# A change to a kernel

A Trainium2 kernel in Tile for eight cores. Each change is traced through the code before it is run; then its result is given, and at the end why.

## The inputs

From the reference program:

~~~python
D_MODEL = 1024
BATCH = 1
SEQ = 512
DEPTH = 2
N_EVEN = (DEPTH + 1) // 2
N_ODD = DEPTH // 2
ALPHA = (2 * DEPTH) ** 0.25
BETA = (8 * DEPTH) ** -0.25
LN_EPS = 1e-5
MLSTM_HEADS = 4
RET_HEADS = 4
HEAD_DIM = D_MODEL // 8
MLSTM_W = MLSTM_HEADS * HEAD_DIM
RET_W = RET_HEADS * HEAD_DIM
CHUNK = 128
CONV_WIDTH = 4
IN0_SPLITS = (MLSTM_W, 2 * MLSTM_W, 3 * MLSTM_W, 4 * MLSTM_W,
              4 * MLSTM_W + MLSTM_HEADS, 4 * MLSTM_W + 2 * MLSTM_HEADS,
              4 * MLSTM_W + 2 * MLSTM_HEADS + RET_W,
              4 * MLSTM_W + 2 * MLSTM_HEADS + 2 * RET_W,
              4 * MLSTM_W + 2 * MLSTM_HEADS + 3 * RET_W)
IN0_COLS = 4 * MLSTM_W + 2 * MLSTM_HEADS + 4 * RET_W
DIL_HEADS = 8
DIL_DH = D_MODEL // 16
DIL_W = DIL_HEADS * DIL_DH
DIL_CONFIGS = ((128, 1), (512, 4), (2048, 16))
IN1_COLS = len(DIL_CONFIGS) * 3 * DIL_W
N_EXPERTS = 32
N_GROUPS = 4
EXPERTS_PER_GROUP = N_EXPERTS // N_GROUPS
TOP_K = 2
D_EXPERT = D_MODEL // 4
MOE_BLOCK = 128
def setup_float32(seed: int = 0) -> dict:
    key = jax.random.key(0)
    ks = jax.random.split(key, 18)
    f32 = jnp.float32
    def nrm(k, shape, scale):
        return jax.random.normal(k, shape, f32) * scale
    return {
        "x": nrm(ks[0], (BATCH, SEQ, D_MODEL), 1.0),
        "w_in_even": nrm(ks[1], (N_EVEN, D_MODEL, IN0_COLS), D_MODEL ** -0.5),
        "i_bias": nrm(ks[2], (N_EVEN, MLSTM_HEADS), 0.1),
        "f_bias": jnp.linspace(3.0, 6.0, MLSTM_HEADS)[None] + nrm(ks[3], (N_EVEN, MLSTM_HEADS), 0.1),
        "conv_w": nrm(ks[4], (N_EVEN, CONV_WIDTH, 2 * MLSTM_W), CONV_WIDTH ** -0.5),
        "conv_b": nrm(ks[5], (N_EVEN, 2 * MLSTM_W), 0.02),
        "mlstm_norm_g": 1.0 + nrm(ks[6], (N_EVEN, MLSTM_W), 0.02),
        "ret_norm_g": 1.0 + nrm(ks[7], (N_EVEN, RET_W), 0.02),
        "w_out_even": nrm(ks[8], (N_EVEN, MLSTM_W + RET_W, D_MODEL), (MLSTM_W + RET_W) ** -0.5 * BETA),
        "w_in_odd": nrm(ks[9], (N_ODD, D_MODEL, IN1_COLS), D_MODEL ** -0.5),
        "w_out_odd": nrm(ks[10], (N_ODD, DIL_W, D_MODEL), DIL_W ** -0.5 * BETA),
        "router_w": nrm(ks[11], (D_MODEL, N_EXPERTS), D_MODEL ** -0.5),
        "router_bias": nrm(ks[12], (N_EXPERTS,), 0.01),
        "w_gate": nrm(ks[13], (DEPTH, N_EXPERTS, D_MODEL, D_EXPERT), D_MODEL ** -0.5),
        "w_up": nrm(ks[14], (DEPTH, N_EXPERTS, D_MODEL, D_EXPERT), D_MODEL ** -0.5),
        "w_down": nrm(ks[15], (DEPTH, N_EXPERTS, D_EXPERT, D_MODEL), D_EXPERT ** -0.5 * BETA),
        "ln_g": 1.0 + nrm(ks[16], (DEPTH, 2, D_MODEL), 0.02),
        "ln_b": nrm(ks[17], (DEPTH, 2, D_MODEL), 0.02),
    }
def setup_float32(seed=0):
    import zlib
    import numpy as np
    out = dict(_drawn_inputs(seed))
    spreads = {}
    factors = {'i_bias': 200.0, 'conv_b': 3.12, 'ret_norm_g': 3.468}
    for name, (base, spread) in spreads.items():
        noise = np.random.default_rng([zlib.crc32(name.encode()), seed]).standard_normal(out[name].shape)
        drawn = base * np.exp(spread * noise) if base else spread * noise
        out[name] = __import__('jax').numpy.asarray(drawn.astype(out[name].dtype))
    for name, factor in factors.items():
        out[name] = (out[name] * factor).astype(out[name].dtype)
    return out
def setup_inputs():
    return {k: jnp.asarray(v).astype(jnp.bfloat16) for k, v in setup_float32(0).items()}
~~~

## The kernel

This version passes the check below. Parts that the changes do not touch are left out, as marked.

~~~python
import math
import numpy as np
import ml_dtypes
from concourse import mybir
import concourse.bass as bass
AF = mybir.ActivationFunctionType
ALU = mybir.AluOpType
BF = mybir.dt.bfloat16
FR = mybir.dt.float32r
I32 = mybir.dt.int32
F32 = mybir.dt.float32
GRP = [list(range(8))]
ALPHA = 4 ** 0.25
EPS = 1e-5
BIG = 1e30
DBG = None
def input_shard_spec():
    c = ("core_a", "core_b", "hbm")
    return {
        "w_gate": (None, c, None, None),
        "w_up": (None, c, None, None),
        "w_down": (None, c, None, None),
    }
def _const_tables():
    p = np.arange(128)
    idn = np.eye(128, dtype=np.float32)
    mbig = np.where(p[:, None] <= p[None, :], 0.0, BIG).astype(np.float32)
    iota = np.tile(p[None, :], (128, 1)).astype(np.float32)
# ... lines 29 to 32 left out
    NEG = -BIG
# ... lines 34 to 45 left out
    io256 = np.tile(np.arange(256)[None, :], (128, 1)).astype(np.float32)
    mm = np.concatenate([iota + 1, es.reshape(128, 256), bt, bo, t64, io256], axis=1)
    cb = np.concatenate([idn, mbig, tri_, mm, a0, a12, b0, b12], axis=1)
# ... lines 49 to 52 left out
        lg = math.log1p(-(2.0 ** (-5.0 - (c % 4))))
# ... lines 54 to 63 left out
        sl = 2.0 ** (-(c + 1)) * 8.0
# ... lines 65 to 69 left out
def kernel(tc, ins, outs):
    nc = tc.nc
    v, s, g, pe, sy = nc.vector, nc.scalar, nc.gpsimd, nc.tensor, nc.sync
    out = outs[0]
    cbn, pcn, ctn, crn = _const_tables()
    cb_d = nc.inline_tensor(cbn, name="cbtab")
# ... lines 76 to 80 left out
    with st:
        W = st.enter_context(tc.sbuf_pool(name="wts", bufs=1))
        A = st.enter_context(tc.sbuf_pool(name="act", bufs=1))
        l0 = contextlib.ExitStack()
        L = l0.enter_context(tc.sbuf_pool(name="l0", bufs=1))
        PS = st.enter_context(tc.psum_pool(name="ps", bufs=1))
        def ps(name, dt=F32, tag="ps"):
            return PS.tile([128, 512 if dt == F32 else 1024], dt, name=name, tag=tag, bufs=6 if tag == "ps" else 2)
        def dump(t, n=None):
            shp = list(t.shape)
            tot = 1
            for q in shp:
                tot *= q
            b = A.tile(shp, BF, name="dbgt", tag="big", bufs=2)
            v.tensor_copy(b[:], t)
            nf = tot // shp[0]
            dst = out[0, :, :].flatten()[0:tot].rearrange("(p f) -> p f", p=shp[0])
            bb = b[:]
            if len(shp) == 3:
                bb = bb.rearrange("p a b -> p (a b)")
            sy.dma_start(out=dst, in_=bb)
# ... lines 102 to 105 left out
        wrm = W.tile([128, 512], BF, name="wrm")
        v.memset(wrm[:], 0.0)
        def warm(n):
            wp = ps("warm")
            for _ in range(n):
                pe.matmul(wp[:], wrm[:, 0:128], wrm[:], start=True, stop=True)
        xsa = L.tile([128, 4, 1024], BF, name="xs", tag="xs")
        xs = [xsa[:, j, :] for j in range(4)]
        x = ins["x"]
        cb = W.tile([128, 2368], BF, name="cb")
        we = ins["w_in_even"]
        wif = L.tile([128, 8, 2], BF, name="wif")
        wvo = L.tile([128, 8, 256], BF, name="wvo")
        wqk = L.tile([128, 8, 256], BF, name="wqk")
        def wcol(off, n):
            return we[0, :, bass.ds(off, n)].rearrange("(k p) f -> p k f", p=128)
        ct = W.tile([128, 8], F32, name="ct")
        cwt = W.tile([128, 4, 2], BF, name="cwt")
        cbt = W.tile([1, 2, 128], BF, name="cbt")
        ifb = W.tile([128, 2], BF, name="ifb")
        ng = W.tile([128, 2], BF, name="ng")
        sy.dma_start(out=xs[0], in_=x[0, 0:128, :])
        s.dma_start(out=cb[:, 0:384], in_=cb_d[:, 0:384])
        s.dma_start(out=xs[1], in_=x[0, 128:256, :])
        sy.dma_start(out=xs[2], in_=x[0, 256:384, :])
        s.dma_start(out=xs[3], in_=x[0, 384:512, :])
        sy.dma_start(out=wif[:, :, 0:1], in_=wcol(h4 + 2048, 1))
        sy.dma_start(out=wif[:, :, 1:2], in_=wcol(h4 + 2052, 1))
# ... lines 134 to 139 left out
        sy.dma_start(out=wqk[:, :, 0:128], in_=wcol(hbase, 128))
        sy.dma_start(out=wqk[:, :, 128:256], in_=wcol(hbase + 512, 128))
        sy.dma_start(out=wvo[:, :, 0:128], in_=wcol(hbase + 1024, 128))
        sy.dma_start(out=wvo[:, :, 128:256], in_=wcol(hbase + 1536, 128))
# ... lines 144 to 146 left out
        pc = W.tile([128, 3], F32, name="pc")
        g.dma_start(out=pc[:], in_=pc_d[:, :])
        wo = W.tile([128, 8, 1024], BF, name="wo", tag="wo")
        xr = W.tile([128, 512], BF, name="xr")
        lg = W.tile([128, 4, 512], BF, name="lg")
        lb = W.tile([128, 4, 512], BF, name="lb")
        for h in range(2):
            sy.dma_start(out=xr[64 * h:64 * h + 64, :], in_=x[0, bass.ds(pid * 64, 64), 512 * h:512 * h + 512])
        for q in range(4):
            sy.dma_start(out=wo[:, q * 2:q * 2 + 2, :], in_=ins["w_out_even"][0, q * 256:q * 256 + 256, :].rearrange("(k p) f -> p k f", p=128))
        def load_ln(i0, i1):
            for h in range(2):
                for t_, d_ in ((lg, "ln_g"), (lb, "ln_b")):
                    sy.dma_start(out=t_[64 * h:64 * h + 64, i0:i1, :],
                                 in_=ins[d_][:, :, 512 * h:512 * h + 512].rearrange("a b f -> (a b) f")[i0:i1].partition_broadcast(64))
        load_ln(0, 1)
        rw = W.tile([128, 8, 32], BF, name="rw")
        sy.dma_start(out=rw[:], in_=ins["router_w"][:, :].rearrange("(k p) e -> p k e", p=128))
        lbT = W.tile([128, 2, 8], BF, name="lbT")
        for l in range(2):
            sy.dma_start(out=lbT[:, l, :], in_=ins["ln_b"][l, 0, :].rearrange("(k p) -> p k", p=128))
        rb = W.tile([64, 32], BF, name="rb")
        sy.dma_start(out=rb[:], in_=ins["router_bias"][:].rearrange("(o e) -> o e", o=1).partition_broadcast(64))
        def alloc_moe(P, l):
            return (P.tile([128, 4, 8, 256], BF, name=f"wg{l}"), P.tile([128, 4, 8, 256], BF, name=f"wu{l}"),
                    P.tile([128, 8, 1024], BF, name=f"wd{l}"))
        def gate(dst, src):
            g.tensor_copy(dst, src)
        def load_gu(l, e):
            wg, wu, _ = mw[l]
            sy.dma_start(out=wg[:, e], in_=ins["w_gate"][l, e].rearrange("(k p) f -> p k f", p=128))
            sy.dma_start(out=wu[:, e], in_=ins["w_up"][l, e].rearrange("(k p) f -> p k f", p=128))
        def load_d(l, e):
            sy.dma_start(out=mw[l][2][:, 2 * e:2 * e + 2, :], in_=ins["w_down"][l, e].rearrange("(k p) f -> p k f", p=128))
        mw = [alloc_moe(W, 0)]
        load_gu(0, 0)
        load_gu(0, 1)
        idn = cb[:, 0:128]
        mbig = cb[:, 128:256]
        trib = cb[:, 256:384]
        iota = cb[:, 384:512]
        esum = cb[:, 512:768].rearrange("p (j t) -> p j t", j=4)
        btri = cb[:, 768:896]
        bone = cb[:, 896:1024]
        tr64 = cb[0:64, 1024:1088]
        io256 = cb[:, 1088:1344]
        mA0, mA12, mB0, mB12 = (cb[:, 1344 + 256 * i:1600 + 256 * i] for i in range(4))
        cA, cNA, c2A, cLG, cHN, cTS, cTB = (ct[:, i:i + 1] for i in range(7))
        idrt = W.tile([128, 128], FR, name="idr")
        v.tensor_copy(idrt[:], idn)
        idr = idrt[:]
        pmft = W.tile([128, 128], FR, name="pmf")
# ... lines 199 to 202 left out
        npmt = W.tile([128, 128], FR, name="npm")
        v.tensor_scalar(npmt[:], pmf, -1.0, None, ALU.mult)
        npm = npmt[:]
        rwr = W.tile([128, 8, 32], FR, name="rwr")
        g.tensor_copy(rwr[:], rw[:])
        rb2 = W.tile([64, 32], F32, name="rb2")
        g.tensor_scalar(rb2[:], rb[:], 2.0, None, ALU.mult)
        brw = []
        onesb = W.tile([128, 128], BF, name="onesb")
        g.memset(onesb[:], 1.0)
        zrow = W.tile([1, 512], BF, name="zrow")
        g.memset(zrow[:], 0.0)
        chalf = W.tile([128, 4], F32, name="chalf")
        g.memset(chalf[:], -0.5)
        warm(8)
        xT = L.tile([128, 8, 512], BF, name="xT")
# ... lines 219 to 227 left out
        cw = L.tile([128, 4, 2], F32, name="cw")
        v.tensor_scalar(cw[:], cwt[:], cA, None, ALU.mult)
        v.tensor_scalar(cw[:, 3, :], cw[:, 3, :], cNA, None, ALU.add)
        cbr = L.tile([1, 2, 128], BF, name="cbr")
        v.tensor_scalar(cbr[:], cbt[:], cA[0:1], None, ALU.mult)
        dgs = []
        for q in range(2):
            dg = L.tile([128, 4, 128], FR, name=f"dg{q}", tag=f"dg{q}")
# ... lines 236 to 238 left out
        gif = L.tile([128, 4, 2], F32, name="gif")
        v.tensor_tensor(gif[:], gp_[:, 0:8].rearrange("p (j c) -> p j c", j=4), ifb[:].unsqueeze(1).to_broadcast([128, 4, 2]), op=ALU.add)
        ff = gif[:, :, 1]
        ab = L.tile([128, 4], F32, name="ab")
# ... lines 243 to 245 left out
        ii = L.tile([128, 4], F32, name="ii")
        g.tensor_scalar(ii[:], gif[:, :, 0], cA, None, ALU.mult)
        lf = L.tile([128, 4], F32, name="lf")
        v.scalar_tensor_tensor(lf[:], ff, 0.0, ab[:], ALU.min, ALU.subtract)
        v.tensor_scalar(lf[:], lf[:], cA, cLG, ALU.mult, ALU.add)
        lh = L.tile([128, 3, 4], BF, name="lh")
        lr = L.tile([128, 4], F32, name="lr")
# ... lines 253 to 257 left out
        def proj(q):
            p_ = ps("qk")
            for k in range(8):
                pe.matmul(p_[:], wqk[:, k, q * 128:(q + 1) * 128], xT[:, k, :], start=k == 0, stop=k == 7)
            pad = L.tile([128, 515], FR, name=f"pad{q}")
            g.memset(pad[:, 0:3].bitcast(F32), 0.0)
            s.copy(pad[:, 3:], p_[:])
            pads.append(pad)
        proj(0)
        fps = ps("fps", tag="acc")
        for t_ in range(3):
# ... lines 269 to 271 left out
        ub = L.tile([128, 4], BF, name="ub")
        v.tensor_tensor(ub[:], ii[:], fps[:, 0:4], op=ALU.subtract)
        u = L.tile([128, 4], F32, name="u")
# ... lines 275 to 279 left out
        Mrow = L.tile([1, 512], BF, name="Mrow")
        v.tensor_tensor_scan(Mrow[:], ur[0:1, :], zrow[:], 0.0, ALU.max, ALU.max)
        def conv(q):
            z = ps("z")
            pe.matmul(z[:], cbr[:, q, :], onesb[0:1, 0:1].to_broadcast([1, 512]), start=True, stop=False)
            for j in range(4):
                pe.matmul(z[:], dgs[q][:, j, :], pads[q][:, j:j + 512], start=False, stop=j == 3)
            sg = L.tile([128, 512], F32, name=f"sg{q}", tag=f"sg{q}")
            s.activation(sg[:], z[:], AF.Tanh, scale=cTS, bias=cTB)
            r_ = L.tile([128, 512], FR, name=f"qkT{q}")
            v.scalar_tensor_tensor(r_[:], sg[:], 1.0, z[:], ALU.add, ALU.mult)
            return r_
# ... lines 292 to 297 left out
        Dt = [L.tile([128, 512 - 128 * j], F32, name=f"D{j}") for j in range(4)]
# ... lines 299 to 303 left out
        vaug = L.tile([128, 4, 129], FR, name="vaug")
# ... lines 305 to 310 left out
        Pall = L.tile([128, 1280], FR, name="Pall", tag="xs")
        for j in range(4):
# ... lines 313 to 315 left out
            P_ = Pall[:, sum(512 - 128 * i for i in range(j)):][:, 0:n]
            v.tensor_tensor(P_, sp[:, 0:n], Dt[j][:], op=ALU.mult)
            Pt.append(P_)
        th = L.tile([128, 4, 128], F32, name="th", tag="dg0")
        pre = L.tile([128, 4, 128], F32, name="pre", tag="dg1")
        t3 = L.tile([128, 4, 128], F32, name="t3")
# ... lines 322 to 330 left out
        Fs = L.tile([128, 4], F32, name="Fs")
        v.tensor_copy(Fs[:], fps[:, 0:4])
        fm = L.tile([128, 4], F32, name="fm")
        v.tensor_tensor(fm[:], Fs[:], mc[:, 0:4], op=ALU.add)
        fmr = L.tile([128, 4], F32, name="fmr")
        g.tensor_scalar(fmr[:], fm[:], cNA, None, ALU.mult)
        einv = L.tile([128, 4], F32, name="einv")
        s.activation(einv[:], fm[:], AF.Exp, scale=-1.0)
        e1 = L.tile([128, 4], F32, name="e1")
        s.activation(e1[:], fmr[:], AF.Exp)
        g.tensor_scalar(e1[:], e1[:], cHN, None, ALU.mult)
        nga = L.tile([128, 2], F32, name="nga")
# ... lines 343 to 345 left out
        hs = L.tile([128, 4, 128], F32, name="hs", tag="sg0")
        den = L.tile([128, 4], F32, name="den")
        bst = L.tile([128, 4, 6], F32, name="bst")
        mv = L.tile([128, 4, 2], F32, name="mv")
        rr = L.tile([128, 4], F32, name="rr")
# ... lines 351 to 369 left out
        rs4 = L.tile([128, 4], F32, name="rs4")
# ... lines 371 to 374 left out
        cn = L.tile([128, 4], F32, name="cn")
        an = L.tile([128, 4], F32, name="an")
        bn = L.tile([128, 4], F32, name="bn")
# ... lines 378 to 380 left out
        yb = L.tile([128, 4, 128], FR, name="yb", tag="sg1")
        yp = ps("yp")
        yT = A.tile([128, 8, 64], BF, name="yT")
# ... lines 384 to 390 left out
        for l in range(2):
# ... lines 392 to 394 left out
            br_ = W.tile([64, 32], F32, name=f"brw{l}")
            v.tensor_copy(br_[:], bp[0:64, 0:32])
            brw.append(br_[:])
        def xchg(o_ap, i_ap, **kw):
            with tc.collective(replica_groups=GRP, shared_outs=[o_ap], sems=1) as cc:
                inc = cc.remote_dma_broadcast_einops(o_ap, i_ap, remote_sem=cc.sems[0], **kw)
                cc.wait_inc(cc.sems[0], inc, acquire=[o_ap])
        ry = A.tile([128, 8, 64], BF, name="ry")
        xchg(ry[:], yT[:], rearrange="R p S t -> S p R t")
        zp = ps("zp")
        for k in range(8):
            for h in range(2):
                pe.matmul(zp[64 * h:64 * h + 64, :], ry[:, k, :], wo[:, k, 512 * h:512 * h + 512], start=k == 0, stop=k == 7)
        l0.close()
        M = st.enter_context(tc.sbuf_pool(name="m1", bufs=1))
        wi1 = M.tile([128, 8, 9, 64], BF, name="wi1")
        mw.append(alloc_moe(M, 1))
        gate(mw[0][0][0:1, 2:4, 0, 0:1], ry[0:1, 0:2, 0:1])
        gate(mw[0][1][0:1, 2:4, 0, 0:1], ry[0:1, 0:2, 0:1])
        for t_ in (lg, lb):
            for h in range(2):
                gate(t_[64 * h:64 * h + 1, 1, 0:1], ry[64 * h:64 * h + 1, 0, 0:1])
        load_gu(0, 2)
        load_gu(0, 3)
        load_ln(1, 4)
        def loads_b(dep):
            gate(mw[0][2][0:1, ::2, 0:1], dep[0:1, 0:4, 0:1])
            gate(cb[0:1, 1344:1345], dep[0:1, 0, 0:1])
            gate(wi1[0:1, :, 0, 0:1], dep[0:1, 0, 0:8].unsqueeze(2))
            for e in range(4):
                load_d(0, e)
            sy.dma_start(out=cb[:, 1344:], in_=cb_d[:, 1344:])
            for k in range(8):
                sy.dma_start(out=wi1[:, k], in_=ins["w_in_odd"][0, 128 * k:128 * k + 128, :].rearrange("p (m f) -> p m f", m=9)[:, :, bass.ds(pid * 64, 64)])
        def loads_c(dep):
            for q in range(2):
                gate(mw[1][q][0:1, 0, 0, 0:1], dep[0:1, 0, 0, 0:1])
            load_gu(1, 0)
        def loads_d(dep):
            for q in range(2):
                gate(mw[1][q][0:1, 1:4, 0, 0:1], dep[0:1, 0:3, 0:1])
            gate(mw[1][2][0:1, ::2, 0:1], dep[0:1, 0:4, 0:1])
            for e in range(1, 4):
                load_gu(1, e)
            for e in range(4):
                load_d(1, e)
        def ln_stats(zps, res, i, nm):
            z_ = A.tile([128, 512], F32, name=f"lnz{nm}", tag="lnz", bufs=1)
            mom = A.tile([128, 2, 2], F32, name=f"lnm{nm}", tag="lnm", bufs=2)
            junk = A.tile([128, 512], BF, name=f"lnh{nm}", tag="lnh", bufs=2)
            for c in range(2):
                cs = slice(256 * c, 256 * c + 256)
                v.scalar_tensor_tensor(z_[:, cs], res[:, cs], ALPHA, zps[:, cs], ALU.mult, ALU.add, accum_out=mom[:, c, 0:1])
                s.activation(junk[:, cs], z_[:, cs], AF.Square, accum_out=mom[:, c, 1:2])
            return z_, mom, junk
        def layernorm(zps, res, i, nm):
            z_, mom, hb = ln_stats(zps, res, i, nm)
            momr = A.tile([128, 2, 2], FR, name=f"lno{nm}", tag="lno", bufs=2)
            v.tensor_copy(momr[:], mom[:])
            mp = ps("mp")
            for c in range(2):
                pe.matmul(mp[:, 0:2], pmf, momr[:, c, :], start=c == 0, stop=c == 1)
            for c in range(2):
                pe.matmul(mp[:, 2:4], npm, momr[:, c, :], start=c == 0, stop=c == 1)
            me = A.tile([128, 4], F32, name=f"lne{nm}", tag="lne", bufs=2)
            v.tensor_copy(me[:], mp[:, 0:4])
            va = A.tile([128, 1], F32, name=f"lnv{nm}", tag="lnv", bufs=2)
            v.scalar_tensor_tensor(va[:], me[:, 2:3], me[:, 0:1], me[:, 1:2], ALU.mult, ALU.add)
            v.tensor_scalar(va[:], va[:], EPS, None, ALU.add)
            g.tensor_tensor(va[:], va[:], chalf[:, 0:1], op=ALU.pow)
            y1 = A.tile([128, 512], FR, name=f"lny{nm}", tag="lny", bufs=1)
            v.scalar_tensor_tensor(y1[:], z_[:], me[:, 0:1], lg[:, i, :], ALU.subtract, ALU.mult)
            v.scalar_tensor_tensor(hb[:], y1[:], va[:], lb[:, i, :], ALU.mult, ALU.add)
            return hb, y1, va
        def resid(y1, va, i, nm):
            hf = A.tile([128, 512], F32, name=f"lnr{nm}", tag="lnr", bufs=1)
            v.scalar_tensor_tensor(hf[:], y1[:], va[:], lb[:, i, :], ALU.mult, ALU.add)
            return hf
        def own_T(hb, nm):
            tp = ps("hT", BF)
            for b in range(4):
                pe.transpose(tp[:, b * 128:(b + 1) * 128], hb[:, b * 128:(b + 1) * 128], idn)
            hT = A.tile([128, 512], BF, name=f"hT{nm}", tag="hTr")
            s.copy(hT[:], tp[:, 0:512])
            return hT
        def moe(hb, y1, va, l):
            nm = f"m{l}"
            T = lambda n, sh, dt=F32: A.tile(sh, dt, name=f"{n}{nm}", tag=f"T{n}")
            wg, wu, wd = mw[l]
            hbg = A.tile([128, 4, 1024], BF, name="hbg", tag="big", bufs=2)
            with tc.collective(replica_groups=GRP, shared_outs=[hbg[:]], sems=1) as cc:
                inc = 0
                for h in range(2):
                    inc += cc.remote_dma_broadcast_einops(
                        hbg[:, :, 512 * h:512 * h + 512],
                        hb[64 * h:64 * h + 64, :].rearrange_multi_partition("(p j) c -> p j c", p=16),
                        remote_sem=cc.sems[0], repeat="R p j c -> S (R p) j c")
                cc.wait_inc(cc.sems[0], inc, acquire=[hbg[:]])
            if l == 0:
                loads_b(hbg)
            tpr = ps("hTr")
            for b in range(4):
                pe.matmul(tpr[:, b * 128:(b + 1) * 128], y1[:, b * 128:(b + 1) * 128], idr, start=True, stop=True)
            hT = A.tile([128, 512], FR, name=f"hTr{nm}", tag="hTr")
            s.copy(hT[:], tpr[:])
# ... lines 500 to 566 left out
            xt = T("xt", [128, 4])
            v.tensor_scalar(xt[:], pr[:, 0:4], 16.5, 112.0, ALU.is_gt, ALU.mult)
            v.scalar_tensor_tensor(xw[:, :, 4], pr[:, 0:4], pc[:, 0:1], xt[:], ALU.add, ALU.add)
            v.tensor_copy(xw[:, :, 0:4], wsl)
            si = ps("si")
# ... lines 572 to 578 left out
                for ee in range(2):
                    v.tensor_copy(sw[64 * ee:64 * ee + 64, b, 1:2], si[64 * ee:64 * ee + 64, 8 * b + 2 * b + ee:8 * b + 2 * b + ee + 1])
                v.tensor_scalar(selx[:, b, :], io256, sw[:, b, 0:1], sw[:, b, 1:2], ALU.is_equal, ALU.mult)
            at = [T(f"at{b}", [128, 2, 2, 64], BF) for b in range(2)]
            for b in range(2):
                gu = ps("gu")
                for half, w_ in enumerate((wg, wu)):
                    for ee in range(2):
                        for fc in range(2):
                            o_ = half * 256 + ee * 128 + fc * 64
                            for k in range(8):
                                pe.matmul(gu[:, o_:o_ + 64], w_[:, 2 * b + ee, k, fc * 128:fc * 128 + 128], xse[:, k, 64 * (2 * b + ee):64 * (2 * b + ee) + 64], start=k == 0, stop=k == 7)
                sl = A.tile([128, 256], BF, name="sl", tag="sl", bufs=2)
                s.activation(sl[:], gu[:, 0:256], AF.Silu)
                v.tensor_tensor(at[b][:].rearrange("p e f c -> p (e f c)"), sl[:], gu[:, 256:512], op=ALU.mult)
            ys_ = T("ys", [128, 2, 1024], BF)
            ys = [ys_[:, b] for b in range(2)]
            for b in range(2):
                yps = [ps(f"yp{c}", tag="acc") for c in range(2)]
                for c in range(2):
                    for fc in range(2):
                        for ee in range(2):
                            pe.matmul(yps[c][64 * ee:64 * ee + 64, :], at[b][:, ee, fc, :], wd[:, 2 * (2 * b + ee) + fc, :].rearrange("p (h c j) -> p c h j", h=2, c=2)[:, c], start=fc == 0, stop=fc == 1)
                s.copy(ys[b][:, 0:512], yps[0][:])
                v.tensor_copy(ys[b][:, 512:1024], yps[1][:])
            zz = ps("zz", tag="acc")
            xo_ = A.tile([128, 2, 2, 2, 256], BF, name="xo", tag="half", bufs=4)
            ro_ = A.tile([128, 2, 2, 2, 256], BF, name="ro", tag="half", bufs=4)
            xo, ro = [xo_[:, c] for c in range(2)], [ro_[:, c] for c in range(2)]
            for c in range(2):
                for q in range(2):
                    xp = ps("xp")
                    for b in range(2):
                        pe.matmul(xp[:], selx[:, b, 128 * q:128 * q + 128], ys[b][:, 512 * c:512 * c + 512], start=b == 0, stop=b == 1)
                    (s.copy if q else v.tensor_copy)(xo[c][:, q].rearrange("p h j -> p (h j)"), xp[:])
            for c in range(2):
                xchg(ro[c], xo[c], rearrange="R (S p) q h c -> S (R p) q h c")
                for q in range(2):
                    for h in range(2):
                        pe.matmul(zz[64 * h:64 * h + 64, 256 * c:256 * c + 256], cmb[:, q, :], ro[c][:, q, h, :], start=q == 0, stop=q == 1)
            m32 = T("m32", [128, 4, 32], BF)
            v.tensor_scalar(m32[:], wga[:], 0.0, None, ALU.is_gt)
            ma = T("ma", [128, 4, 8], BF)
            v.tensor_reduce(ma[:], wga[:].rearrange("p j (c e) -> p j c e", c=8), mybir.AxisListType.X, ALU.max)
            v.tensor_scalar(ma[:], ma[:], 0.0, None, ALU.is_gt)
            ec = ps("ec")
            for j in range(4):
                pe.matmul(ec[:, 0:32], onesb[:], m32[:, j, :], start=j == 0, stop=j == 3)
            for j in range(4):
                pe.matmul(ec[:, 64:72], bone, ma[:, j, :], start=j == 0, stop=j == 3)
            e2 = T("e2", [128, 2])
            v.tensor_reduce(e2[:, 0:1], ec[:, 0:32], mybir.AxisListType.X, ALU.max)
            v.tensor_reduce(e2[:, 1:2], ec[:, 64:72], mybir.AxisListType.X, ALU.max)
            ef = T("ef", [128, 2], BF)
            v.tensor_scalar(ef[:, 0:1], e2[:, 0:1], 64.5, None, ALU.is_gt)
            v.tensor_scalar(ef[:, 1:2], e2[:, 1:2], 32.5, None, ALU.is_gt)
            fl = ps("fl")
            pe.matmul(fl[0:1, 0:2], onesb[:, 0:1], ef[:], start=True, stop=True)
            cntf = T("cntf", [1, 1])
            v.tensor_reduce(cntf[:], fl[0:1, 0:2], mybir.AxisListType.X, ALU.add)
            cnt = T("cnt", [1, 1], I32)
            v.tensor_copy(cnt[:], cntf[:])
            def dense():
                po = T("po", [128, 4])
                pq = ps("pq")
                pe.matmul(pq[:, 0:4], trib, mk[:, :, 4], start=True, stop=False)
                for j in range(1, 4):
                    pe.matmul(pq[:, j:4], onesb[:], mk[:, 0:4 - j, 4], start=False, stop=j == 3)
                v.tensor_tensor(po[:], pq[:, 0:4], mk[:, :, 4], op=ALU.mult)
                wgt = T("wgt", [128, 4, 4], BF)
                v.tensor_copy(wgt[:], wsl)
                pout = [A.tile([128, 4, 2, 256], BF, name=f"pout{c}", tag="half", bufs=4) for c in range(2)]
                U = lambda n, t, sh, dt=BF: A.tile(sh, dt, name=f"{n}{nm}", tag=f"T{t}")
                for b in range(4):
                    fsel = U("fsel", "sel", [128, 4, 128])
                    for j in range(4):
                        if b:
                            v.tensor_scalar(xt[:, 0:1], po[:, j:j + 1], -128.0 * b, None, ALU.add)
                        else:
                            v.tensor_copy(xt[:, 0:1], po[:, j:j + 1])
                        v.tensor_scalar(fsel[:, j, :], iota, xt[:, 0:1], None, ALU.is_equal)
                    stp = ps("stp", BF)
                    for j in range(4):
                        pe.transpose(stp[:, j * 128:(j + 1) * 128], fsel[:, j, :], idn)
                    selT = U("selT", "selx", [128, 4, 128])
                    s.copy(selT[:].rearrange("p a b -> p (a b)"), stp[:, 0:512])
                    fx = U("fx", "xse", [128, 8, 128])
                    for q in range(2):
                        gp = ps("gp")
                        for k in range(4):
                            for j in range(4):
                                pe.matmul(gp[:, k * 128:(k + 1) * 128], hbg[:, j, (q * 4 + k) * 128:(q * 4 + k + 1) * 128], fsel[:, j, :], start=j == 0, stop=j == 3)
                        (s.copy if q else v.tensor_copy)(fx[:, q * 4:q * 4 + 4, :].rearrange("p a b -> p (a b)"), gp[:])
                    wbp = ps("wbp")
                    for e in range(4):
                        for j in range(4):
                            pe.matmul(wbp[:, e * 128:(e + 1) * 128], wgt[:, j, e:e + 1].to_broadcast([128, 128]), fsel[:, j, :], start=j == 0, stop=j == 3)
                    wbs = U("wbs", "at0x", [128, 4, 1, 128])
                    s.copy(wbs[:].rearrange("p a o b -> p (a o b)"), wbp[:])
                    fyy = U("fyy", "ys", [128, 2, 1024])
                    fat = fyy[:, 0, :].rearrange("p (f c) -> p f c", f=8)
                    for e in range(4):
                        gu = ps("gu")
                        for half, w_ in enumerate((wg, wu)):
                            for fc in range(2):
                                o_ = half * 256 + fc * 128
                                for k in range(8):
                                    pe.matmul(gu[:, o_:o_ + 128], w_[:, e, k, fc * 128:fc * 128 + 128], fx[:, k, :], start=k == 0, stop=k == 7)
                        sl = A.tile([128, 256], BF, name="sl", tag="sl", bufs=2)
                        s.activation(sl[:], gu[:, 0:256], AF.Silu)
                        v.tensor_tensor(sl[:], sl[:], gu[:, 256:512], op=ALU.mult)
                        v.tensor_tensor(fat[:, 2 * e:2 * e + 2, :], sl[:].rearrange("p (a b) -> p a b", a=2), wbs[:, e, :, :].to_broadcast([128, 2, 128]), op=ALU.mult)
                    fys = fyy[:, 1, :]
                    for c in range(2):
                        yd = ps("yd")
                        for f in range(8):
                            pe.matmul(yd[:], fat[:, f, :], wd[:, f, :].rearrange("p (h c j) -> p c h j", h=2, c=2)[:, c], start=f == 0, stop=f == 7)
                        s.copy(fys[:, 512 * c:512 * c + 512], yd[:])
                    for c in range(2):
                        for j in range(4):
                            sp_ = ps("scat")
                            pe.matmul(sp_[:], selT[:, j, :], fys[:, 512 * c:512 * c + 512], start=True, stop=True)
                            dst = pout[c][:, j, :, :].rearrange("p h j -> p (h j)")
                            if b:
                                v.tensor_tensor(dst, dst, sp_[:], op=ALU.add)
                            else:
                                v.tensor_copy(dst, sp_[:])
                rp = [A.tile([128, 4, 2, 256], BF, name=f"rp{c}", tag="half", bufs=4) for c in range(2)]
                for c in range(2):
                    xchg(rp[c][:], pout[c][:], rearrange="R (S p) j h c -> S (R p) j h c")
                    for h in range(2):
                        for j in range(4):
                            pe.matmul(zz[64 * h:64 * h + 64, 256 * c:256 * c + 256], esum[:, j, :], rp[c][:, j, h, :], start=j == 0, stop=j == 3)
            rv = nc.values_load(cnt[:], min_val=0, max_val=512)
            with tc.If(rv > 0):
                dense()
            if l == 0:
                loads_c(ro[0])
            return zz
        def odd(hb):
            wo1 = W.tile([64, 8, 1024], BF, name="wo1", tag="wo")
            sy.dma_start(out=wo1[:], in_=ins["w_out_odd"][0].rearrange("(k p) f -> p k f", p=64))
            qk1 = A.tile([66, 6, 512], BF, name="qk1", tag="Tys")
            sy.dma_start(out=qk1[64:66, :, :], in_=cr_d[bass.ds(pid, 1), :, :, :].rearrange("o a b t -> (o a) b t"))
            hT = own_T(hb, "odd")
            hg = A.tile([128, 8, 512], BF, name="hg", tag="big", bufs=2)
            xchg(hg[:], hT[:], repeat="R p c -> S p R c")
            loads_d(hg)
            kch = [(b, h) for h in range(2) for b in range(4)]
            def hsl(k, toks=None):
                h, b = k // 4, k % 4
                return hg[:, :, b * 128 + h * 64:b * 128 + h * 64 + 64]
            for c in range(3):
                p_ = ps("qk1")
                for k in range(8):
                    pe.matmul(p_[:], wi1[:, k, 3 * c:3 * c + 2, :].rearrange("p a b -> p (a b)"), hsl(k), start=k == 0, stop=k == 7)
                s.copy(qk1[0:64, c, :], p_[0:64, :])
                v.tensor_copy(qk1[0:64, 3 + c, :], p_[64:128, :])
            vA = A.tile([128, 3, 4, 65], BF, name="vA", tag="Tsel")
            g.memset(vA[:, :, :, 64:65], 1.0)
            hgc = A.tile([128, 8, 512], BF, name="hgc", tag="big", bufs=2)
# ... lines 740 to 750 left out
            mx = A.tile([128, 8], F32, name="mx")
# ... lines 752 to 771 left out
            mxb = A.tile([128, 8], BF, name="mxb")
# ... lines 773 to 776 left out
            nm0 = A.tile([1, 512], F32, name="nm0")
            s.copy(nm0[:], mr[0][0:1, :])
            nM = A.tile([1, 512], BF, name="nM")
            v.tensor_tensor(nM[:].rearrange("o (a r) -> o a r", r=4), nm0[:].rearrange("o (a r) -> o a r", r=4), mr[1][0:1, :].rearrange("o (r a) -> o a r", r=4), op=ALU.min)
            PT0 = A.tile([128, 4, 4, 128], BF, name="PT0", tag="half", bufs=4)
            g.memset(PT0[:], 0.0)
            PT1 = A.tile([128, 4, 256], BF, name="PT1", tag="half", bufs=4)
# ... lines 784 to 811 left out
            dr = A.tile([128, 4, 1], F32, name="dr")
            v.tensor_copy(dr[:], opv[:, :, 64:65])
            v.reciprocal(dr[:], dr[:])
            yq = A.tile([128, 4, 64], BF, name="yq", tag="sl", bufs=2)
            v.tensor_tensor(yq[:], opv[:, :, 0:64], dr[:].to_broadcast([128, 4, 64]), op=ALU.mult)
            yp_ = ps("yp_", BF)
            for r in range(4):
                pe.transpose(yp_[0:64, r * 128:r * 128 + 128], yq[:, r, :], idn)
            y1 = A.tile([64, 8, 64], BF, name="y1", tag="Tselx")
            s.copy(y1[:].rearrange("p s t -> p (s t)").rearrange("p (a r) -> p r a", r=4), yp_[0:64, 0:512].rearrange("p (r a) -> p r a", r=4))
            r1 = A.tile([64, 8, 64], BF, name="r1", tag="Tat0x")
            xchg(r1[:], y1[:], rearrange="R p S t -> S p R t")
            zp = ps("zp1")
            for k in range(8):
                for h in range(2):
                    pe.matmul(zp[64 * h:64 * h + 64, :], r1[:, k, :], wo1[:, k, 512 * h:512 * h + 512], start=k == 0, stop=k == 7)
            return zp
        h0, y0, v0 = layernorm(zp[:], xr[:], 0, "a")
        if DBG == "h0":
            dump(h0[:]); return
        f0 = resid(y0, v0, 0, "a")
        z1 = moe(h0, y0, v0, 0)
        h1, y1_, v1 = layernorm(z1[:], f0[:], 1, "b")
        if DBG == "h1":
            dump(h1[:]); return
        f1 = resid(y1_, v1, 1, "b")
        z2 = odd(h1)
        h2, y2, v2 = layernorm(z2[:], f1[:], 2, "c")
        if DBG == "h2":
            dump(h2[:]); return
        f2 = resid(y2, v2, 2, "c")
        z3 = moe(h2, y2, v2, 1)
        h3, _, _ = layernorm(z3[:], f2[:], 3, "d")
        if DBG == "h3":
            dump(h3[:]); return
        fin = A.tile([128, 4, 1024], BF, name="fin", tag="big", bufs=2)
        with tc.collective(replica_groups=GRP, shared_outs=[fin[:]], sems=1) as cc:
            inc = 0
            for h in range(2):
                inc += cc.remote_dma_broadcast_einops(
                    fin[:, :, 512 * h:512 * h + 512],
                    h3[64 * h:64 * h + 64, :].rearrange_multi_partition("(p j) c -> p j c", p=16),
                    remote_sem=cc.sems[0], repeat="R p j c -> S (R p) j c")
            cc.wait_inc(cc.sems[0], inc, acquire=[fin[:]])
        sy.dma_start(out=out[0, :, :].rearrange("(p j) c -> p j c", j=4), in_=fin[:])
~~~

## The check

Each version is built for the chip and then run in the instruction-level simulator with its race detector on. The run must end, and the outputs must be finite and agree with the reference within bounds. A version can fail by a data race, a semaphore race, a deadlock, NaN or inf, wrong values, a read of memory that it has not written, or a refusal by the build. The simulator fills memory that was never written with NaN and refuses most reads of bytes that still belong to an earlier tile. Tile gives a tile its slot at its first write; tiles of one tag take their slots in the order in which the code first writes them, while other ready work may be reordered; a deadlock over slots is found when the kernel is built.

## Change 1, to the kernel above

~~~diff
--- before.py
+++ after.py
@@ -179,8 +179,9 @@
         def load_d(l, e):
             sy.dma_start(out=mw[l][2][:, 2 * e:2 * e + 2, :], in_=ins["w_down"][l, e].rearrange("(k p) f -> p k f", p=128))
         mw = [alloc_moe(W, 0)]
-        load_gu(0, 0)
-        load_gu(0, 1)
+        for e in range(4):
+            load_gu(0, e)
+        load_ln(1, 4)
         idn = cb[:, 0:128]
         mbig = cb[:, 128:256]
         trib = cb[:, 256:384]
@@ -409,32 +410,29 @@
         M = st.enter_context(tc.sbuf_pool(name="m1", bufs=1))
         wi1 = M.tile([128, 8, 9, 64], BF, name="wi1")
         mw.append(alloc_moe(M, 1))
-        gate(mw[0][0][0:1, 2:4, 0, 0:1], ry[0:1, 0:2, 0:1])
-        gate(mw[0][1][0:1, 2:4, 0, 0:1], ry[0:1, 0:2, 0:1])
-        for t_ in (lg, lb):
-            for h in range(2):
-                gate(t_[64 * h:64 * h + 1, 1, 0:1], ry[64 * h:64 * h + 1, 0, 0:1])
-        load_gu(0, 2)
-        load_gu(0, 3)
-        load_ln(1, 4)
+        gate(mw[0][2][0:1, ::2, 0:1], ry[0:1, 0:4, 0:1])
+        for e in range(4):
+            load_d(0, e)
         def loads_b(dep):
-            gate(mw[0][2][0:1, ::2, 0:1], dep[0:1, 0:4, 0:1])
             gate(cb[0:1, 1344:1345], dep[0:1, 0, 0:1])
             gate(wi1[0:1, :, 0, 0:1], dep[0:1, 0, 0:8].unsqueeze(2))
-            for e in range(4):
-                load_d(0, e)
-            sy.dma_start(out=cb[:, 1344:], in_=cb_d[:, 1344:])
+            for q in range(2):
+                gate(mw[1][q][0:1, 0:2, 0, 0:1], dep[0:1, 0:2, 0:1])
             for k in range(8):
                 sy.dma_start(out=wi1[:, k], in_=ins["w_in_odd"][0, 128 * k:128 * k + 128, :].rearrange("p (m f) -> p m f", m=9)[:, :, bass.ds(pid * 64, 64)])
-        def loads_c(dep):
-            for q in range(2):
-                gate(mw[1][q][0:1, 0, 0, 0:1], dep[0:1, 0, 0, 0:1])
+            sy.dma_start(out=cb[:, 1344:], in_=cb_d[:, 1344:])
+            wo1 = W.tile([64, 8, 1024], BF, name="wo1", tag="wo")
+            gate(wo1[0:1, 0, 0:1], dep[0:1, 0, 0:1])
+            sy.dma_start(out=wo1[:], in_=ins["w_out_odd"][0].rearrange("(k p) f -> p k f", p=64))
             load_gu(1, 0)
+            load_gu(1, 1)
+            wos.append(wo1)
+        wos = []
         def loads_d(dep):
             for q in range(2):
-                gate(mw[1][q][0:1, 1:4, 0, 0:1], dep[0:1, 0:3, 0:1])
+                gate(mw[1][q][0:1, 2:4, 0, 0:1], dep[0:1, 0:2, 0:1])
             gate(mw[1][2][0:1, ::2, 0:1], dep[0:1, 0:4, 0:1])
-            for e in range(1, 4):
+            for e in range(2, 4):
                 load_gu(1, e)
             for e in range(4):
                 load_d(1, e)
@@ -477,7 +475,7 @@
             hT = A.tile([128, 512], BF, name=f"hT{nm}", tag="hTr")
             s.copy(hT[:], tp[:, 0:512])
             return hT
-        def moe(hb, y1, va, l):
+        def moe(hb, y1, va, res, l):
             nm = f"m{l}"
             T = lambda n, sh, dt=F32: A.tile(sh, dt, name=f"{n}{nm}", tag=f"T{n}")
             wg, wu, wd = mw[l]
@@ -579,6 +577,28 @@
                 for ee in range(2):
                     v.tensor_copy(sw[64 * ee:64 * ee + 64, b, 1:2], si[64 * ee:64 * ee + 64, 8 * b + 2 * b + ee:8 * b + 2 * b + ee + 1])
                 v.tensor_scalar(selx[:, b, :], io256, sw[:, b, 0:1], sw[:, b, 1:2], ALU.is_equal, ALU.mult)
+            m32 = T("m32", [128, 4, 32], BF)
+            v.tensor_scalar(m32[:], wga[:], 0.0, None, ALU.is_gt)
+            ma = T("ma", [128, 4, 8], BF)
+            v.tensor_reduce(ma[:], wga[:].rearrange("p j (c e) -> p j c e", c=8), mybir.AxisListType.X, ALU.max)
+            v.tensor_scalar(ma[:], ma[:], 0.0, None, ALU.is_gt)
+            ec = ps("ec")
+            for j in range(4):
+                pe.matmul(ec[:, 0:32], onesb[:], m32[:, j, :], start=j == 0, stop=j == 3)
+            for j in range(4):
+                pe.matmul(ec[:, 64:72], bone, ma[:, j, :], start=j == 0, stop=j == 3)
+            e2 = T("e2", [128, 2])
+            v.tensor_reduce(e2[:, 0:1], ec[:, 0:32], mybir.AxisListType.X, ALU.max)
+            v.tensor_reduce(e2[:, 1:2], ec[:, 64:72], mybir.AxisListType.X, ALU.max)
+            ef = T("ef", [128, 2], BF)
+            v.tensor_scalar(ef[:, 0:1], e2[:, 0:1], 64.5, None, ALU.is_gt)
+            v.tensor_scalar(ef[:, 1:2], e2[:, 1:2], 32.5, None, ALU.is_gt)
+            fl = ps("fl")
+            pe.matmul(fl[0:1, 0:2], onesb[:, 0:1], ef[:], start=True, stop=True)
+            cntf = T("cntf", [1, 1])
+            v.tensor_reduce(cntf[:], fl[0:1, 0:2], mybir.AxisListType.X, ALU.add)
+            cnt = T("cnt", [1, 1], I32)
+            v.tensor_copy(cnt[:], cntf[:])
             at = [T(f"at{b}", [128, 2, 2, 64], BF) for b in range(2)]
             for b in range(2):
                 gu = ps("gu")
@@ -601,6 +621,7 @@
                             pe.matmul(yps[c][64 * ee:64 * ee + 64, :], at[b][:, ee, fc, :], wd[:, 2 * (2 * b + ee) + fc, :].rearrange("p (h c j) -> p c h j", h=2, c=2)[:, c], start=fc == 0, stop=fc == 1)
                 s.copy(ys[b][:, 0:512], yps[0][:])
                 v.tensor_copy(ys[b][:, 512:1024], yps[1][:])
+            rv = nc.values_load(cnt[:], min_val=0, max_val=512)
             zz = ps("zz", tag="acc")
             xo_ = A.tile([128, 2, 2, 2, 256], BF, name="xo", tag="half", bufs=4)
             ro_ = A.tile([128, 2, 2, 2, 256], BF, name="ro", tag="half", bufs=4)
@@ -611,33 +632,10 @@
                     for b in range(2):
                         pe.matmul(xp[:], selx[:, b, 128 * q:128 * q + 128], ys[b][:, 512 * c:512 * c + 512], start=b == 0, stop=b == 1)
                     (s.copy if q else v.tensor_copy)(xo[c][:, q].rearrange("p h j -> p (h j)"), xp[:])
-            for c in range(2):
-                xchg(ro[c], xo[c], rearrange="R (S p) q h c -> S (R p) q h c")
-                for q in range(2):
-                    for h in range(2):
-                        pe.matmul(zz[64 * h:64 * h + 64, 256 * c:256 * c + 256], cmb[:, q, :], ro[c][:, q, h, :], start=q == 0, stop=q == 1)
-            m32 = T("m32", [128, 4, 32], BF)
-            v.tensor_scalar(m32[:], wga[:], 0.0, None, ALU.is_gt)
-            ma = T("ma", [128, 4, 8], BF)
-            v.tensor_reduce(ma[:], wga[:].rearrange("p j (c e) -> p j c e", c=8), mybir.AxisListType.X, ALU.max)
-            v.tensor_scalar(ma[:], ma[:], 0.0, None, ALU.is_gt)
-            ec = ps("ec")
-            for j in range(4):
-                pe.matmul(ec[:, 0:32], onesb[:], m32[:, j, :], start=j == 0, stop=j == 3)
-            for j in range(4):
-                pe.matmul(ec[:, 64:72], bone, ma[:, j, :], start=j == 0, stop=j == 3)
-            e2 = T("e2", [128, 2])
-            v.tensor_reduce(e2[:, 0:1], ec[:, 0:32], mybir.AxisListType.X, ALU.max)
-            v.tensor_reduce(e2[:, 1:2], ec[:, 64:72], mybir.AxisListType.X, ALU.max)
-            ef = T("ef", [128, 2], BF)
-            v.tensor_scalar(ef[:, 0:1], e2[:, 0:1], 64.5, None, ALU.is_gt)
-            v.tensor_scalar(ef[:, 1:2], e2[:, 1:2], 32.5, None, ALU.is_gt)
-            fl = ps("fl")
-            pe.matmul(fl[0:1, 0:2], onesb[:, 0:1], ef[:], start=True, stop=True)
-            cntf = T("cntf", [1, 1])
-            v.tensor_reduce(cntf[:], fl[0:1, 0:2], mybir.AxisListType.X, ALU.add)
-            cnt = T("cnt", [1, 1], I32)
-            v.tensor_copy(cnt[:], cntf[:])
+            with tc.collective(replica_groups=GRP, shared_outs=[ro_[:]], sems=2) as cc:
+                incs = [cc.remote_dma_broadcast_einops(ro[c], xo[c], remote_sem=cc.sems[c], rearrange="R (S p) q h c -> S (R p) q h c") for c in range(2)]
+                for c in range(2):
+                    cc.wait_inc(cc.sems[c], incs[c], acquire=[ro[c]])
             def dense():
                 po = T("po", [128, 4])
                 pq = ps("pq")
@@ -647,7 +645,8 @@
                 v.tensor_tensor(po[:], pq[:, 0:4], mk[:, :, 4], op=ALU.mult)
                 wgt = T("wgt", [128, 4, 4], BF)
                 v.tensor_copy(wgt[:], wsl)
-                pout = [A.tile([128, 4, 2, 256], BF, name=f"pout{c}", tag="half", bufs=4) for c in range(2)]
+                pout_ = A.tile([128, 2, 4, 2, 256], BF, name="pout", tag="big", bufs=2)
+                pout = [pout_[:, c] for c in range(2)]
                 U = lambda n, t, sh, dt=BF: A.tile(sh, dt, name=f"{n}{nm}", tag=f"T{t}")
                 for b in range(4):
                     fsel = U("fsel", "sel", [128, 4, 128])
@@ -670,25 +669,25 @@
                                 pe.matmul(gp[:, k * 128:(k + 1) * 128], hbg[:, j, (q * 4 + k) * 128:(q * 4 + k + 1) * 128], fsel[:, j, :], start=j == 0, stop=j == 3)
                         (s.copy if q else v.tensor_copy)(fx[:, q * 4:q * 4 + 4, :].rearrange("p a b -> p (a b)"), gp[:])
                     wbp = ps("wbp")
-                    for e in range(4):
-                        for j in range(4):
-                            pe.matmul(wbp[:, e * 128:(e + 1) * 128], wgt[:, j, e:e + 1].to_broadcast([128, 128]), fsel[:, j, :], start=j == 0, stop=j == 3)
-                    wbs = U("wbs", "at0x", [128, 4, 1, 128])
-                    s.copy(wbs[:].rearrange("p a o b -> p (a o b)"), wbp[:])
+                    for j in range(4):
+                        pe.matmul(wbp[:, 0:4], fsel[:, j, :], wgt[:, j, :], start=j == 0, stop=j == 3)
+                    wbs = U("wbs", "wbs", [128, 4], F32)
+                    v.tensor_copy(wbs[:], wbp[:, 0:4])
                     fyy = U("fyy", "ys", [128, 2, 1024])
                     fat = fyy[:, 0, :].rearrange("p (f c) -> p f c", f=8)
+                    fys = fyy[:, 1, :]
                     for e in range(4):
                         gu = ps("gu")
                         for half, w_ in enumerate((wg, wu)):
-                            for fc in range(2):
-                                o_ = half * 256 + fc * 128
-                                for k in range(8):
-                                    pe.matmul(gu[:, o_:o_ + 128], w_[:, e, k, fc * 128:fc * 128 + 128], fx[:, k, :], start=k == 0, stop=k == 7)
+                            for k in range(8):
+                                pe.matmul(gu[:, 256 * half:256 * half + 256], fx[:, k, :], w_[:, e, k, :], start=k == 0, stop=k == 7)
                         sl = A.tile([128, 256], BF, name="sl", tag="sl", bufs=2)
                         s.activation(sl[:], gu[:, 0:256], AF.Silu)
-                        v.tensor_tensor(sl[:], sl[:], gu[:, 256:512], op=ALU.mult)
-                        v.tensor_tensor(fat[:, 2 * e:2 * e + 2, :], sl[:].rearrange("p (a b) -> p a b", a=2), wbs[:, e, :, :].to_broadcast([128, 2, 128]), op=ALU.mult)
-                    fys = fyy[:, 1, :]
+                        v.scalar_tensor_tensor(sl[:], sl[:], wbs[:, e:e + 1], gu[:, 256:512], ALU.mult, ALU.mult)
+                        ft = ps("ft", BF)
+                        for f in range(2):
+                            pe.transpose(ft[:, 128 * f:128 * f + 128], sl[:, 128 * f:128 * f + 128], idn)
+                        s.copy(fat[:, 2 * e:2 * e + 2, :].rearrange("p a b -> p (a b)"), ft[:, 0:256])
                     for c in range(2):
                         yd = ps("yd")
                         for f in range(8):
@@ -705,22 +704,27 @@
                                 v.tensor_copy(dst, sp_[:])
                 rp = [A.tile([128, 4, 2, 256], BF, name=f"rp{c}", tag="half", bufs=4) for c in range(2)]
                 for c in range(2):
-                    xchg(rp[c][:], pout[c][:], rearrange="R (S p) j h c -> S (R p) j h c")
+                    xchg(rp[c][:], pout[c], rearrange="R (S p) j h c -> S (R p) j h c")
+                zd = ps("zd")
+                for c in range(2):
                     for h in range(2):
                         for j in range(4):
-                            pe.matmul(zz[64 * h:64 * h + 64, 256 * c:256 * c + 256], esum[:, j, :], rp[c][:, j, h, :], start=j == 0, stop=j == 3)
-            rv = nc.values_load(cnt[:], min_val=0, max_val=512)
+                            pe.matmul(zd[64 * h:64 * h + 64, 256 * c:256 * c + 256], esum[:, j, :], rp[c][:, j, h, :], start=j == 0, stop=j == 3)
+                v.scalar_tensor_tensor(res[:], zd[:], 1.0 / ALPHA, res[:], ALU.mult, ALU.add)
+                v.tensor_scalar(cmb[:], cmb[:], 0.0, None, ALU.mult)
             with tc.If(rv > 0):
                 dense()
-            if l == 0:
-                loads_c(ro[0])
+            for c in range(2):
+                for q in range(2):
+                    for h in range(2):
+                        pe.matmul(zz[64 * h:64 * h + 64, 256 * c:256 * c + 256], cmb[:, q, :], ro[c][:, q, h, :], start=q == 0, stop=q == 1)
             return zz
         def odd(hb):
-            wo1 = W.tile([64, 8, 1024], BF, name="wo1", tag="wo")
-            sy.dma_start(out=wo1[:], in_=ins["w_out_odd"][0].rearrange("(k p) f -> p k f", p=64))
+            wo1 = wos[0]
             qk1 = A.tile([66, 6, 512], BF, name="qk1", tag="Tys")
             sy.dma_start(out=qk1[64:66, :, :], in_=cr_d[bass.ds(pid, 1), :, :, :].rearrange("o a b t -> (o a) b t"))
             hT = own_T(hb, "odd")
+            warm(16)
             hg = A.tile([128, 8, 512], BF, name="hg", tag="big", bufs=2)
             xchg(hg[:], hT[:], repeat="R p c -> S p R c")
             loads_d(hg)
@@ -830,7 +834,7 @@
         if DBG == "h0":
             dump(h0[:]); return
         f0 = resid(y0, v0, 0, "a")
-        z1 = moe(h0, y0, v0, 0)
+        z1 = moe(h0, y0, v0, f0, 0)
         h1, y1_, v1 = layernorm(z1[:], f0[:], 1, "b")
         if DBG == "h1":
             dump(h1[:]); return
@@ -840,7 +844,7 @@
         if DBG == "h2":
             dump(h2[:]); return
         f2 = resid(y2, v2, 2, "c")
-        z3 = moe(h2, y2, v2, 1)
+        z3 = moe(h2, y2, v2, f2, 1)
         h3, _, _ = layernorm(z3[:], f2[:], 3, "d")
         if DBG == "h3":
             dump(h3[:]); return
~~~

### Trace

1. The hunks, in order.
- Prologue: `load_gu(0, e)` for all four experts and `load_ln(1, 4)` move up, ungated; they write `wg0`, `wu0`, `lg`, `lb`.
- After `l0.close()`: the old gates go; a gate on `mw[0][2]` from `ry`, then `load_d(0, e)`. `loads_b` now gates and loads `cb[:, 1344:]`, `wi1`, `wo1` (tag "wo") and experts 0 and 1 of layer 1. `loads_c` goes. `loads_d` starts at expert 2.
- `moe` gains `res`. The overflow count (`m32` to `cnt`) moves before the expert matmuls; `values_load` moves before `zz`.
- The two `xchg` calls become one collective with `sems=2`; the `zz` matmuls move after the If.
- `dense`: `pout_` on tag "big", `wbs` as `[128, 4]` F32 under new tag "Twbs", swapped gate/up operands, a transpose into `fat`, bank `zd`, a write of `res`, and a zeroing of `cmb`.
- `odd` takes `wos[0]` and gains `warm(16)`. The callers pass `f0` and `f2`.

2. Prologue loads. `wg0` is `[128, 4, 8, 256]` in W, a fresh tile; `load_gu(0, e)` writes `wg[:, e]`, disjoint slices. `load_ln(0, 1)` wrote row 0; `load_ln(1, 4)` writes rows 1 to 3 once. Does anything still write these slices later? The removed gates and loads were the only others. Closed: each byte has one writer.

3. `gate(mw[0][2][0:1, ::2, 0:1], ry[0:1, 0:4, 0:1])`: `wd` is `[128, 8, 1024]`, so `::2` gives four rows; the source is `[1, 4, 1]`. The shapes match. Each load overwrites rows 2e and 2e+1, including the gated element, so write-after-write is tracked on the tile. GpSimd touches SBUF only.

4. `loads_b(hbg)`. `dep` is `[128, 4, 1024]`. `mw[1][q][0:1, 0:2, 0, 0:1]` is `[1, 2, 1]`, `dep[0:1, 0:2, 0:1]` the same. `wo1[0:1, 0, 0:1]` is `[1, 1]`, `dep[0:1, 0, 0:1]` `[1, 1]`. `load_gu(1, 0)` and `load_gu(1, 1)` then overwrite both gated elements.
Does `wo1` take the slot of `wo` while it is read? Tag "wo" in W has `bufs=1`, and both tiles are 8·1024·2 = 16 KiB. The last reads of `wo` are the `zp` matmuls, traced before `layernorm` and `moe`; the first write of `wo1` is the gate, traced after. The release waits for those matmuls, none of which depends on `wo1`. No cycle.
`wos = []` is bound after the def and before the first call, and layer 1 skips `loads_b` under `if l == 0`. `odd` then reads `wos[0]`, written by the DMA.

5. `cb[:, 1344:]` is now loaded after `wi1`. Its readers `mA0` to `mB12` belong to the odd layer, whose body is partly left out; `io256` is `cb[:, 1088:1344]`, outside the gated range. The tail write precedes every odd reader in program order.

6. Moved count. `m32` and `ma` read `wga`, which the old text also read from after this place. Is `wga` written by here? Its writer is in unseen lines 500–566, and no printed line between the new place and the old writes it. The old order read it after `at`, `ys` and the exchange, none of which names it. The tiles `m32` to `cnt` have their own tags, used once per layer. `ec` and `fl` take "ps" banks, six in rotation; `ec` is read by the two reduces, `fl` by one. In `ec`, columns 0–31 and 64–71 are successive groups with disjoint columns; the second group's start clears bits, not data, and the first is complete by then.

7. "acc" has two banks. `yps` for b=0 takes both, b=1 takes both after their copies, and `zz` takes one after that. When is `zz` first written? Now after the If. Does any "acc" tile get written in `dense`? `gu`, `ft`, `yd`, `sp_`, `zd`, `pq`, `stp`, `gp` and `wbp` are all "ps". So `zz` is the next acc tile in code order.

8. The exchange. `shared_outs=[ro_[:]]` covers both halves; `cc.sems[0]` is awaited for `incs[0]` with `ro[0]`, `cc.sems[1]` for `incs[1]` with `ro[1]`. One semaphore per transfer, so neither wait can be met by the other's increments. Can a peer write into `ro_` before this core has released the earlier tile in that slot? The old `xchg` declared `ro[c]`; the new one declares the whole tile, which covers both targets.
`ro_` is `[128, 2, 2, 2, 256]` BF, 4 KiB, tag "half", `bufs=4`.

9. Slots of "half" with the new lifetimes. `xo_` and `ro_` take two of four; `ro_` lives past the If. In `dense`, `rp0` and `rp1` take the other two, 4·2·256·2 = 4 KiB each. `pout` left the tag, so the four suffice even with `ro_` held. In the odd layer `PT0` and `PT1` follow, after `zz`'s matmuls release `ro_`. No wait on a later instruction arises.

10. "big" holds two of 8 KiB: `hbg` is 4·1024·2 = 8192 B; `pout_` is 2·4·2·256·2 = 8192 B. In layer 0 `hbg` is one, `pout_` the other. Layer 1: `hg` and `hgc` from `odd`, then `hbg`, then `pout_`, then `fin`. Is an older big tile alive inside `dense`? `hgc` in layer 1 has its last reader in `odd`, traced before. `hbg` is still read in `dense` by the `gp` matmuls, and it keeps its own slot. Two suffice.

11. `dense` operands. `wbp[:, 0:4]`: stationary `fsel[:, j, :]` `[128 tok, 128 slots]`, moving `wgt[:, j, :]` `[128 tok, 4]`, giving `[slot, 4]`; the token partition agrees. `wbs` is F32, a per-partition scalar.
`gu[:, 256*half:...]`: stationary `fx[:, k, :]` `[128 d, 128 slot]`, moving `w_[:, e, k, :]` `[128 d, 256 f]`, giving `[slot, f]`. Two groups run one after the other in one bank with disjoint columns.
`sl` is `[slot, f]`; `scalar_tensor_tensor(sl, sl, wbs[:, e:e+1], gu[:, 256:512], mult, mult)` has one PSUM tensor input, which the Trainium skill allows VectorE. `ft` is BF from a BF input, `[f, slot]`, transposed per 128 columns: even count, aligned. `fat[:, 2e+f, :]` is `[f, slot]`, matching `wd[:, f, :]`, whose row 2e+fc holds expert e's rows fc·128 on. For e=3 it fills rows 6 and 7, so all eight are written before `yd`.

12. "ps" rotation in `dense`: `pq`; then `stp`, `gp`, `wbp`; then `gu`, `ft`; then `yd`; then `sp_`; then `zd`. Each is evacuated by the next step. Nothing outside holds a "ps" bank across the If: `xp`, `si`, `pr` and `fl` have all been read, except for readers of earlier names in unseen lines. `xt[:, 0:1]` is still written in `dense` as before.

13. The algebra of `dense`. Formerly it rewrote `zz` with start=True. Now `res += zd / ALPHA`, and `cmb` is zeroed, so `zz` becomes 0·`ro`. `ln_stats` forms `res*ALPHA + zps`, which gives `ALPHA*f0 + zd`. That is the same sum. Is `0·ro` finite? `ro_` is exchanged unconditionally and filled from finite `xo`.
`res` is `f0` or `f2`, tag "lnr", `bufs=1`. `f0` is written by `resid` before `moe` and read by the next `layernorm`; `f1` comes after that. `v.scalar_tensor_tensor(res[:], zd[:], 1.0/ALPHA, res[:], ...)` has one PSUM and one SBUF input, in place and of equal pattern.
Does `cmb` have a form that `v.tensor_scalar` may zero? Its allocation is in unseen lines; it serves as a stationary operand `cmb[:, q, :]`. Its dtype is not visible.

14. Does `dense`'s exchange stay consistent across cores? `cnt` comes from `wga`, gathered state, and `dense` was conditional and held two `xchg` calls already. `values_load` now precedes the exchange; `cnt` is written earlier. `rv` lives in registers through the `xp` matmuls and the collective, whose code uses none of them by name. Between `values_load` and the If lies no other register loop.

15. `warm(16)` writes a "ps" bank `wp` that nothing reads, as at the first `warm(8)`; each of the sixteen matmuls has start and stop set. The tile is released after its last matmul, with no reader to wait for. `hT` does not depend on it.

16. Space: Twbs adds 32 B per partition (16 B, padded to 32); "half" and "big" are unchanged in size, and "wo" is shared. Tag "Tat0x" lost its `[128, 4, 1, 128]` tile, and `r1` alone still uses it at 8·64·2 = 1 KiB, so that shrinks or holds. Growth is nil.

17. Weighing. No step found a fault. The riskiest new access is the late read of `ro_` after the If, closed by `pout_` going to "big" so that "half" never needs a fifth slot; the `res`/`cmb` rewrite comes next, closed by `res[:, cs], ALPHA` in `ln_stats`. What remains open is the unseen `cmb` and `wga` writers. The forecast is that the version passes.

Verdict before the run: it passes the check (chance of passing: 80 in 100).

### Result

The version passed the check.

## Why change 1 passed

A near version deadlocked:

~~~text
concourse.bass_interp.DeadlockException: Deadlock detected!
Tile pout0_1040 (needed by I-1030, BassTileConditionalBlock from kernel.py::712) is waiting for a slot of tag 'half' of pool 'act' (bufs=4); only 1 of that tag's slots is held (by ro_965), but this control-flow block can't start until as many are free as its body uses.
If the tiles on a line above must be live at the same time, raise bufs= for their tag or give some of them another tag.
Core 0, ins I-1875, InstMatmult from kernel.py::717 deadlocked waiting for instruction I-1874, InstTensorScalarPtr from kernel.py::710 to complete in instruction I-1875
[cut]
~~~

From that version to this one (the hunks that bear on the fault; 5 others are left out):

~~~diff
--- before.py
+++ after.py
@@ -643,5 +646,6 @@
                 wgt = T("wgt", [128, 4, 4], BF)
                 v.tensor_copy(wgt[:], wsl)
-                pout = [A.tile([128, 4, 2, 256], BF, name=f"pout{c}", tag="half", bufs=4) for c in range(2)]
+                pout_ = A.tile([128, 2, 4, 2, 256], BF, name="pout", tag="big", bufs=2)
+                pout = [pout_[:, c] for c in range(2)]
                 U = lambda n, t, sh, dt=BF: A.tile(sh, dt, name=f"{n}{nm}", tag=f"T{t}")
                 for b in range(4):
@@ -701,5 +705,5 @@
                 rp = [A.tile([128, 4, 2, 256], BF, name=f"rp{c}", tag="half", bufs=4) for c in range(2)]
                 for c in range(2):
-                    xchg(rp[c][:], pout[c][:], rearrange="R (S p) j h c -> S (R p) j h c")
+                    xchg(rp[c][:], pout[c], rearrange="R (S p) j h c -> S (R p) j h c")
                 zd = ps("zd")
                 for c in range(2):
~~~

It holds because the conditional block asks for no more "half" slots than are free while `ro_` stays alive. The message states the rule: a control-flow block "can't start until as many are free as its body uses". The tag has `bufs=4`. `ro_` is read after the If by the `zz` matmuls, so one slot is held throughout; `xo_` has had its last read, the sends. The body now uses two "half" tiles, `rp0` and `rp1`, and three are free.

In the near version `pout` was two more tiles of that tag: `pout0`, `pout1`, `rp0`, `rp1`, four in all. With one slot "held (by ro_965)" only three could be free, and `ro` is released only by the `zz` matmuls behind the block. These cannot go ahead of it, because they read `cmb`, which the body zeroes: the message's last line has a matmul wait for that `tensor_scalar`. The block waits for the slot, the slot for the matmuls, the matmuls for the block.

The line that prevents this is `pout_ = A.tile([128, 2, 4, 2, 256], BF, name="pout", tag="big", bufs=2)`: one 8192 B tile on a two-slot tag where `hbg` holds the other. Change 1 also moves the count and `values_load` and merges the exchange; those do not change how many "half" tiles the body uses. In the older passing kernel the same four `pout` and `rp` tiles fitted: the `zz` matmuls read `ro[c]` before the If, and the one read of `ro` written behind it, `loads_c(ro[0])` in layer 0, needs nothing that the body writes, so it was free to be scheduled ahead of the block.

On a chip. No chip run of this version is shown, and a pass in the simulator leaves that open.

The trace in hindsight. The forecast was right. Step 9 decided it, with step 10 for "big".
Step 9, "the other two": `xo_` is finished before the block, so three slots are free for `rp0` and `rp1`, one more than they need.
Step 8, "One semaphore per transfer, so neither wait can be met by the other's increments" holds; `cc.wait_inc` itself executes nothing here, and later accesses of `ro[c]` wait.
Step 16, "Growth is nil", is false by the same step's own count: Twbs is a new tag and adds 32 B.
Steps 6, 12 and 13 leaned on left-out lines for `wga`, earlier banks and `cmb`; the pass settles these for the simulator.

To carry over. When a tile's last read moves from before a Tile conditional block to after it and depends on something the body writes, count that tag's slots held across the block by tiles that the body does not use plus all tiles of the tag that the body uses against `bufs`.
